# A change to a kernel

A Trainium2 kernel in Tile. Each change is traced through the code before it is run; then its result is given, and at the end why.

## The inputs

From the reference program:

~~~python
D_MODEL = 1024
BATCH = 1
SEQ = 512
DEPTH = 2
DEC_BATCH = 1
DEC_SEQ = 256
PAST_LEN = 128
GRID_W = 64
HEAD_DIM = 64
NA_HEADS = 8
NA_WIDTH = NA_HEADS * HEAD_DIM
NA_WIN_H_MAX = 8
NA_WIN_W = 16
GQA_Q_HEADS = 8
GQA_KV_HEADS = 2
GQA_Q_WIDTH = GQA_Q_HEADS * HEAD_DIM
GQA_KV_WIDTH = GQA_KV_HEADS * HEAD_DIM
ROPE_AXIS_DIM = HEAD_DIM // 2
ROPE_THETA = 10000.0
Q_BLOCK = 128
EPS = 1e-6
IN_SPLITS = (NA_WIDTH, NA_WIDTH, NA_WIDTH, NA_WIDTH,
             GQA_Q_WIDTH, GQA_KV_WIDTH, GQA_KV_WIDTH, GQA_Q_WIDTH,
             D_MODEL, D_MODEL)
D_IN = sum(IN_SPLITS)
kernel_name = "hybrid_natten_gqa_axial_encoder"
_drawn_inputs = setup_inputs
def setup_inputs(seed: int = 0) -> dict:
    key = jax.random.key(seed)
    ks = jax.random.split(key, 16)
    f32 = jnp.float32
    d = D_MODEL
    nrm = lambda k, shape: jax.random.normal(k, shape, dtype=f32)
    return {
        "x_prompt": nrm(ks[0], (BATCH, SEQ, d)),
        "x_sample": nrm(ks[1], (DEC_BATCH, DEC_SEQ, d)),
        "c_prompt": nrm(ks[2], (BATCH, d)),
        "c_sample": nrm(ks[3], (DEC_BATCH, d)),
        "norm_g": 1.0 + 0.02 * nrm(ks[4], (DEPTH, d)),
        "w_ada": nrm(ks[5], (DEPTH, d, 3 * d)) * (0.5 * d ** -0.5),
        "b_ada": 0.01 * nrm(ks[6], (DEPTH, 3 * d)),
        "w_in": nrm(ks[7], (DEPTH, d, D_IN)) * d ** -0.5,
        "b_gate": 0.01 * nrm(ks[8], (DEPTH, 2 * d)),
        "rpb": 0.02 * nrm(ks[9], (DEPTH, NA_HEADS, 2 * NA_WIN_H_MAX - 1, 2 * NA_WIN_W - 1)),
        "q_norm_g": 1.0 + 0.02 * nrm(ks[10], (DEPTH, HEAD_DIM)),
        "k_norm_g": 1.0 + 0.02 * nrm(ks[11], (DEPTH, HEAD_DIM)),
        "w_pa": nrm(ks[12], (DEPTH, NA_WIDTH, d)) * NA_WIDTH ** -0.5,
        "w_pb": nrm(ks[13], (DEPTH, GQA_Q_WIDTH, d)) * GQA_Q_WIDTH ** -0.5,
        "w_out": nrm(ks[14], (DEPTH, d, d)) * d ** -0.5,
        "final_g": 1.0 + 0.02 * nrm(ks[15], (d,)),
    }
def setup_inputs(seed=0):
    import zlib
    import numpy as np
    out = dict(_drawn_inputs(seed))
    spreads = {}
    factors = {'norm_g': 8.0,
     'b_ada': 8.0,
     'b_gate': 8.0,
     'rpb': 8.0,
     'q_norm_g': 8.0,
     'k_norm_g': 8.0,
     'final_g': 2.847}
    for name, (base, spread) in spreads.items():
        noise = np.random.default_rng([zlib.crc32(name.encode()), seed]).standard_normal(out[name].shape)
        drawn = base * np.exp(spread * noise) if base else spread * noise
        out[name] = __import__('jax').numpy.asarray(drawn.astype(out[name].dtype))
    for name, factor in factors.items():
        out[name] = (out[name] * factor).astype(out[name].dtype)
    return out
~~~

## The kernel

This version passes the check below. Parts that the changes do not touch are left out, as marked.

~~~python
from contextlib import ExitStack
import concourse.bass as bass
import concourse.tile as tile
from concourse import mybir
from concourse._compat import with_exitstack
F32 = mybir.dt.float32
F32R = mybir.dt.float32r
BF16 = mybir.dt.bfloat16
I32 = mybir.dt.int32
AF = mybir.ActivationFunctionType
ALU = mybir.AluOpType
AX = mybir.AxisListType
D = 1024
KC = 8
NP = 512
NS = 256
NT = NP + NS
DEPTH = 2
EPS = 1e-6
# ... lines 20 to 26 stand in the diff
    hidp = ctx.enter_context(tc.tile_pool(name="hidp", bufs=1))
    wp = ctx.enter_context(tc.tile_pool(name="wp", bufs=2))
    vp = ctx.enter_context(tc.tile_pool(name="vp", bufs=2))
    genp = ctx.enter_context(tc.tile_pool(name="genp", bufs=1))
    ppool = ctx.enter_context(tc.tile_pool(name="ppool", bufs=4))
    ptp = ctx.enter_context(tc.tile_pool(name="ptp", bufs=2))
    up = ctx.enter_context(tc.tile_pool(name="up", bufs=1))
    bmp = ctx.enter_context(tc.tile_pool(name="bmp", bufs=2))
    smp = ctx.enter_context(tc.tile_pool(name="smp", bufs=6))
    drp = ctx.enter_context(tc.tile_pool(name="drp", bufs=1, space=bass.MemoryType.DRAM))
    ps_acc = ctx.enter_context(tc.tile_pool(name="ps_acc", bufs=3, space=bass.MemoryType.PSUM))
    ps_s = ctx.enter_context(tc.tile_pool(name="ps_s", bufs=2, space=bass.MemoryType.PSUM))
    ps_t = ctx.enter_context(tc.tile_pool(name="ps_t", bufs=2, space=bass.MemoryType.PSUM))
    ps_o = ctx.enter_context(tc.tile_pool(name="ps_o", bufs=1, space=bass.MemoryType.PSUM))
    ident = const.tile([128, 128], F32, name="ident")
    ones = const.tile([128, 128], F32, name="ones")
    masks = const.tile([128, 4, 256], BF16, name="masks")
    vecs = const.tile([128, 120], F32, name="vecs")
    cst = const.tile([128, 160], F32R, name="cst")
    csil = const.tile([128, 3, 16], F32, name="csil")
    ada_sc = const.tile([128, 8, 2], F32, name="ada_sc")
    ada_t = {}
    for l in range(DEPTH):
        for k in ("a", "shift", "gate"):
            ada_t[l, k] = const.tile([128, 8, 2], F32, name=f"ada_{k}{l}")
    bgh = const.tile([128, 32], F32, name="bgh")
    def v_c():
        return vecs[:, 0:16]
    def v_ng(l):
        return vecs[:, 16 + 8 * l:24 + 8 * l]
    def v_bada(l, s):
        o = 32 + 24 * l + 8 * s
        return vecs[:, o:o + 8]
    v_fg = vecs[:, 112:120]
    def pitch(ap):
        return ap.ap[0]
    def mm(out, lhsT, rhs, start, stop):
        T.matmul(out=out, lhsT=lhsT, rhs=rhs, start=start, stop=stop, skip_group_check=True)
    free = [f"g{i}" for i in range(NGEN)]
    owner = {}
    def galloc(shape, dtype, name):
        tag = free.pop(0)
        t = genp.tile(shape, dtype, tag=tag, name=name)
        owner[id(t)] = (tag, t)
        return t
    def gfree(t):
        tag, _ = owner.pop(id(t))
        free.append(tag)
    step_no = [0]
    later = {}
# ... lines 77 to 82 stand in the diff
        for fn in later.pop(step_no[0], []):
            fn()
    def slot_one():
        for fn in slots.pop(0):
            fn()
    def step(fn):
        fn()
        step_no[0] += 1
        run_later()
        if slots:
            credit[0] += rate[0]
            while credit[0] >= 1.0 and slots:
                credit[0] -= 1.0
# ... lines 96 to 101 stand in the diff
            run_later()
    raws = {}
    wts = {}
    n_half = wst.shape[0]
    loaded = [0]
    def w_load(upto):
        while loaded[0] < min(upto, n_half):
            i = loaded[0]
            r = wp.tile([128, 1024], F32, tag="raw", name="raw")
            S.dma_start(out=r, in_=wst[i])
            raws[i] = r
            loaded[0] += 1
    chunk_of = {}
    pos = [0]
    splits = []
    def plan_chunk(name, nh):
        chunk_of[name] = (pos[0], nh)
        for k in range(nh):
            splits.append((name, k))
        pos[0] += nh
    done_split = [0]
    def split_one():
# ... lines 124 to 127 left out
        w_load(i + 1)
        if k == 0:
            wts[name] = (
# ... lines 131 to 133 left out
        hi, lo = wts[name]
        r = raws.pop(i)
        rv = r.rearrange("p (k n) -> p k n", k=4)
        h = hi[:, 4 * k:4 * k + 4, :]
        A.activation(out=h, in_=rv, func=AF.Copy)
        V.tensor_sub(out=lo[:, 4 * k:4 * k + 4, :], in0=rv, in1=h.bitcast(F32))
        done_split[0] += 1
        w_load(i + 3)
    def need_split(name):
        a, n = chunk_of[name]
        while done_split[0] < a + n:
            split_one()
    def ahead(name, at):
        a, n = chunk_of[name]
        nxt = a + n
        if done_split[0] <= nxt + 1 and done_split[0] >= nxt and nxt < len(splits):
            nm = splits[nxt][0]
            nn = chunk_of[nm][1]
            if done_split[0] < nxt + nn:
                split_one()
    hid = {}
    def make_hid(l, xs):
        rb = rms_bc(xs)
        pend = []
        for k in range(KC):
            x = xs[k]
            hi = hidp.tile([128, NT], F32R, tag=f"hh{k}", name=f"hh{k}")
            lo = hidp.tile([128, NT], F32R, tag=f"hl{k}", name=f"hl{k}")
            t1 = galloc([128, NT], F32, "t1")
            for g, (o, n) in enumerate(((0, NP), (NP, NS))):
                V.scalar_tensor_tensor(
                    out=t1[:, o:o + n], in0=x[:, o:o + n], scalar=ada_t[l, "a"][:, k, g:g + 1],
                    in1=rb[g], op0=ALU.mult, op1=ALU.mult)
                A.activation(out=hi[:, o:o + n], in_=t1[:, o:o + n], func=AF.Identity,
                             bias=ada_t[l, "shift"][:, k, g:g + 1])
            pend.append((k, t1, hi, lo))
            if len(pend) > 1:
                hid_lo(l, *pend.pop(0))
            hid[k] = (hi, lo)
        hid_lo(l, *pend.pop(0))
    def hid_lo(l, k, t1, hi, lo):
        for g, (o, n) in enumerate(((0, NP), (NP, NS))):
            V.scalar_tensor_tensor(
                out=lo[:, o:o + n], in0=t1[:, o:o + n], scalar=ada_t[l, "shift"][:, k, g:g + 1],
                in1=hi[:, o:o + n].bitcast(F32), op0=ALU.add, op1=ALU.subtract)
        gfree(t1)
    sq_state = {}
    def sumsq_add(k, x):
        if k == 0:
            a = galloc([128, NT], F32, "ssq")
            sq_state["a"] = a
            A.activation(out=a, in_=x, func=AF.Square)
        else:
            q = galloc([128, NT], F32, "sq")
            A.activation(out=q, in_=x, func=AF.Square)
            V.tensor_add(out=sq_state["a"], in0=sq_state["a"], in1=q)
            gfree(q)
    def newton(x, n):
        y = smp.tile([128, n], F32, tag=f"ny{n}", name="ny", bufs=1)
        a = smp.tile([128, n], F32, tag=f"na{n}", name="na", bufs=1)
        V.tensor_scalar(out=y.bitcast(I32), in0=x.bitcast(I32), scalar1=1, scalar2=None,
# ... lines 195 to 256 stand in the diff
        def mms(out, i, k, st):
            hh, hl = hid[k]
            sl = slice(128 * i, 128 * i + 128)
            mm(out, hh[:, sl], hi[:, k, :], st, False)
            mm(out, hh[:, sl], lo[:, k, :], False, False)
            mm(out, hl[:, sl], hi[:, k, :], False, k == KC - 1)
        if kouter:
            accs = [ps_acc.tile([128, 2, 256], F32, tag="acc", name="acct") for _ in range(3)]
            for k in range(KC):
                def f(k=k):
                    for i in range(6):
                        mms(accs[i // 2][:, i % 2, :], i, k, k == 0 and i % 2 == 0)
                    if k in (2, 4):
                        ahead(name, k)
                step(f)
# ... lines 272 to 275 left out
        for b in range(3):
            for j in range(4):
                def f(b=b, j=j):
                    if j == 0:
                        cur[b] = ps_acc.tile([128, 2, 256], F32, tag="acc", name="acct")
# ... lines 281 to 288 left out
    def feat_chunk(name, src, nk, evac, ksteps=2):
        need_split(name)
        hi, lo = wts.pop(name)
        cur = {}
        per = ksteps
        def mms(out, m, g, k, st):
            xh, xl = src[k]
            sl = slice(0, NP) if g == 0 else slice(NP, NT)
            ms = slice(128 * m, 128 * m + 128)
            mm(out, hi[:, k, ms], xh[:, sl], st, False)
            mm(out, hi[:, k, ms], xl[:, sl], False, False)
            mm(out, lo[:, k, ms], xh[:, sl], False, k == nk - 1)
        cnt = [0]
        for g in range(2):
            for m in range(2):
                kk = per * (1 + g)
                for k0 in range(0, nk, kk):
                    def f(g=g, m=m, k0=k0, kk=kk):
                        if k0 == 0:
                            if g == 0:
                                cur[m, 0] = ps_acc.tile([128, NP], F32, tag="acc", name="accp")
                            elif m == 0:
                                s_ = ps_acc.tile([128, 2, NS], F32, tag="acc", name="accs")
                                cur[0, 1] = s_[:, 0, :]
                                cur[1, 1] = s_[:, 1, :]
                        for k in range(k0, k0 + kk):
                            mms(cur[m, g], m, g, k, k == 0 and (g == 0 or m == 0))
                        if k0 + kk == nk:
                            if g == 0:
                                evac(m, 0, cur[m, 0])
                            elif m == 1:
# ... lines 320 to 326 left out
    def evac_v(v4, b, acc):
        tiles = slice(2 * b, 2 * b + 2)
# ... lines 329 to 334 left out
        src = acc.rearrange("p t (r e d) -> p (t r) e d", e=2, d=64)
        A.activation(out=hi_o, in_=src, func=AF.Copy)
        V.tensor_sub(out=lo_o, in0=src, in1=hi_o.bitcast(F32))
    def evac_q(Q, hp, src, sl, fold=False, scale=0.125):
# ... lines 339 to 346 left out
        for s, a, b in pieces:
            h, lo = Q[p0:p0 + 64, a:b], Q[p1:p1 + 64, a:b]
            if fold and a == 0:
                h = h.rearrange("p (s n) -> p s n", s=2)
                lo = lo.rearrange("p (s n) -> p s n", s=2)
# ... lines 352 to 357 left out
        A.activation(out=h, in_=src[p0:p0 + 64], func=AF.Copy)
        A.activation(out=Kh[p1:p1 + 64, sl], in_=src[p0:p0 + 64], func=AF.Copy)
        V.tensor_sub(out=Kl[p0:p0 + 64, sl], in0=src[p0:p0 + 64], in1=h.bitcast(F32))
        V.tensor_sub(out=Kl[p1:p1 + 64, sl], in0=src[p0:p0 + 64], in1=h.bitcast(F32))
# ... lines 362 to 365 left out
        A.activation(out=tmp[p0:p0 + 64, 0:n], in_=op[p1:p1 + 64, 0:n], func=AF.Copy, scale=0.5)
        V.scalar_tensor_tensor(out=dst[p0:p0 + 64, o:o + n], in0=op[p0:p0 + 64, 0:n], scalar=0.5,
                               in1=tmp[p0:p0 + 64, 0:n], op0=ALU.mult, op1=ALU.add)
    def evac_pt(t):
        h = ptp.tile([128, 2, 256], F32R, tag="pth", name="pth")
        lo = ptp.tile([128, 2, 256], F32R, tag="ptl", name="ptl")
        A.activation(out=h, in_=t, func=AF.Copy)
        V.tensor_sub(out=lo, in0=t, in1=h.bitcast(F32))
        return h, lo
    def bm_build(l, h):
        U = up.tile([128, 1184], F32, tag="u", name="u")
        base = rpb[l, h]
        S.dma_start(out=U[:, 0:473], in_=bass.AP(base.tensor, base.offset + 236, [[15, 16], [1, 8], [1, 473]]))
        S.dma_start(out=U[:, 474:474 + 709], in_=bass.AP(base.tensor, base.offset, [[15, 32], [1, 4], [1, 709]]))
# ... lines 380 to 385 left out
        def add(o, mk, u, r):
# ... lines 387 to 396 left out
    def na_slots(l, h, base, Q, Kh, Kl, v4, dst, on_done, first):
        st = {}
# ... lines 399 to 439 left out
        def trans(w):
# ... lines 441 to 445 left out
            else:
                for q in range(2):
                    blk = 2 * w + q
                    if blk in (0, 3):
                        src = p_of(0, 0 if blk == 0 else 1)
# ... lines 451 to 499 left out
    def gqa_slots(base, h, Q, Kh, Kl, vg, dst, on_done):
        st = {}
# ... lines 502 to 523 left out
        def exps(i):
            sp, ss = st["s", i]
            P = ppool.tile([128, 512], F32, tag="p", name="gp")
            if i < 4:
                A.activation(out=P, in_=sp, func=AF.Exp, bias=ss[:, 0:1], accum_out=ss[:, 2:3])
            else:
                for j in range(2):
                    A.activation(out=P[:, 256 * j:256 * j + 256], in_=sp[:, 256 * j:256 * j + 256], func=AF.Exp,
                                 bias=ss[:, j:j + 1], accum_out=ss[:, 2 + j:3 + j])
            st["p", i] = P
        def norm(i):
            _, ss = st.pop(("s", i))
# ... lines 536 to 539 left out
            for j in range(n):
                V.tensor_scalar(out=P[:, w * j:w * j + w], in0=P[:, w * j:w * j + w],
                                scalar1=ss[:, 4 + j:5 + j], scalar2=None, op0=ALU.mult)
        def trans(half, w):
            t = ps_t.tile([128, 2, 256], F32, tag="t", name="gtp")
            for q in range(2):
                for j in range(2):
                    if half < 2:
                        b = 2 * w + q
                        src = st["p", 2 * half + j][:, 128 * b:128 * b + 128]
                    else:
                        src = st["p", 4][:, 256 * j + 128 * q:256 * j + 128 * q + 128]
                    T.transpose(t[:, q, 128 * j:128 * j + 128], src, ident)
            st["t", half, w] = t
        def ev(half, w):
            st["pt", half, w] = evac_pt(st.pop(("t", half, w)))
        def pv(half):
            o = ps_o.tile([128, NP], F32, tag="o", name="go")
            nb = 4 if half < 2 else 2
            n = 0
            for b in range(nb):
                for pt in st["pt", half, b // 2]:
                    mm(o[:, 0:256], vg[:, (b if half < 2 else 4 + b), vi, :], pt[:, b % 2, :], n == 0, n == 2 * nb - 1)
                    n += 1
            st["o", half] = o
        def ov(half):
            evac_o(dst, hp, st.pop(("o", half)), 256 * half, 256)
        for i, k in enumerate((0, 1, 2, 3, 8)):
# ... lines 568 to 579 left out
        at(10, lambda: ev(1, 1))
        at(11, lambda: pv(1))
        at(12, lambda: ov(1))
        at(12, lambda: trans(2, 0))
        at(13, lambda: ev(2, 0))
        at(14, lambda: pv(2))
        at(15, lambda: ov(2))
        at(9, on_done)
    bms = {}
    slots_abs = []
    def push_slots(upto=None):
        n = len(slots_abs) if upto is None else min(upto, len(slots_abs))
        while pushed[0] < n:
            slots.append(slots_abs[pushed[0]])
            pushed[0] += 1
# ... lines 595 to 602 stand in the diff
        order += [("za", l, 0), ("za", l, 1)]
# ... lines 604 to 621 stand in the diff
    todo = list(order)
    def nxt(name):
        assert todo.pop(0) == name, name
    with tc.manual_schedule():
        A.dma_start(out=vecs, in_=vec)
        A.dma_start(out=ident, in_=eye)
        V.memset(ones, 1.0)
# ... lines 629 to 637 stand in the diff
        V.scalar_tensor_tensor(out=u, in0=th, scalar=1.0, in1=v_c(), op0=ALU.add, op1=ALU.mult)
        V.tensor_scalar(out=cs, in0=u, scalar1=0.5, scalar2=None, op0=ALU.mult)
        c4 = cst[:, 0:32].rearrange("p (k f) -> p k f", f=4)
        csv = cs.rearrange("p (k g) -> p k g", g=2)
# ... lines 642 to 661 stand in the diff
                cell = {}
                def evv(b, acc):
                    if not cell:
                        cell[0] = vp.tile([128, 6, 4, 128], F32R, tag="v", name="v4")
                    evac_v(cell[0], b, acc)
                token_chunk(("va", l, i), evv, kouter)
                v4s[i] = cell[0]
            va(0, True)
            va(1, False)
            oa = {}
            slots_abs.clear()
            pushed[0] = 0
            slot_base = 0
            for p in range(4):
                nxt(("pair", l, p))
                Qs = [galloc([128, NT], F32R, "Q") for _ in range(2)]
                Khs = [galloc([128, NT], F32R, "Kh") for _ in range(2)]
                Kls = [galloc([128, NT], F32R, "Kl") for _ in range(2)]
# ... lines 680 to 686 left out
                feat_chunk(("pair", l, p), hid, KC, evp)
                oa[p] = galloc([128, NT], F32, "oa")
                for hp in range(2):
                    h = 2 * p + hp
                    def dn(hp=hp, Qs=Qs, Khs=Khs, Kls=Kls):
                        gfree(Qs[hp])
                        gfree(Khs[hp])
                        gfree(Kls[hp])
# ... lines 695 to 697 left out
            gn = galloc([128, 4, 64], F32, "gn")
            S.dma_start(out=gn, in_=gain[l].unsqueeze(0).to_broadcast([128, 4, 64]))
            tr = galloc([128, 6, 2, 64], F32, "tr")
            S.dma_start(out=tr, in_=trig)
            tabs = []
            for w in range(2):
                tb = galloc([128, 6, 2, 64], F32, "tab")
                for s in range(2):
                    V.tensor_mul(out=tb[:, :, s, :], in0=tr[:, :, s, :],
                                 in1=gn[:, 2 * w + s].unsqueeze(1).to_broadcast([128, 6, 64]))
                tabs.append(tb)
            gfree(gn)
            gfree(tr)
            GQ = [None] * 8
            GK = []
            def rope_evac(nh, tab, cell, b, acc):
                w = 64 * nh
                src = acc[:, :, 0:w].rearrange("p t (h d) -> p t h d", d=64)
                if not cell:
                    cell["r"] = [galloc([128, 3, 256], F32, "rr") for _ in range(2 if nh == 4 else 1)]
                    cell["ss"] = smp.tile([128, 6, nh], F32, tag=f"qss{nh}", name="qss", bufs=2)
                r, ss = cell["r"], cell["ss"]
                t1 = galloc([128, 2, nh, 64], F32, "rt1")
                t2 = galloc([128, 2, nh, 64], F32, "rt2")
                sq = galloc([128, 2, nh, 64], F32, "rsq")
                A.activation(out=sq, in_=src, func=AF.Square)
                for j in range(2):
                    i = 2 * b + j
                    cb = tab[:, i, 0, :].unsqueeze(1).to_broadcast([128, nh, 64])
                    V.tensor_mul(out=t1[:, j], in0=src[:, j], in1=cb)
                    for e in range(2):
                        sb = tab[:, i, 1, 32 * e:32 * e + 32].unsqueeze(1).to_broadcast([128, nh, 32])
# ... lines 730 to 732 left out
                    dst = r[i // 3][:, i % 3, :] if nh == 4 else r[0][:, i // 2, w * (i % 2):w * (i % 2) + w]
# ... lines 734 to 739 left out
            def rope_finish(nh, cell):
# ... lines 741 to 745 left out
                for i in range(6):
                    w = 64 * nh
                    dst = r[i // 3][:, i % 3, :] if nh == 4 else r[0][:, i // 2, w * (i % 2):w * (i % 2) + w]
# ... lines 749 to 752 left out
            def qb(i):
                nxt(("qb", l, i))
                cell = {}
# ... lines 756 to 778 left out
            cell = {}
            vg = vp.tile([128, 6, 4, 128], F32R, tag="v", name="vg")
            GK = []
            def kv_evac(b, acc):
# ... lines 783 to 785 left out
                src = acc[:, :, 128:256].rearrange("p t (k d) -> p t k d", d=64)
                for e in range(2):
                    hi = bass.AP(base.tensor, base.offset + 192 * e, [pp, [512, 2], [256, 2], [1, 64]])
                    lo = bass.AP(base.tensor, base.offset + 64 + 64 * e, [pp, [512, 2], [256, 2], [1, 64]])
# ... lines 790 to 794 left out
            def ktr():
# ... lines 796 to 803 left out
                for t_ in cell["r"]:
                    gfree(t_)
                for t_ in tabs:
                    gfree(t_)
# ... lines 808 to 811 left out
            def zev(m, o, zt, chunk, ps, g):
                c, n = RNG[g]
                sl = slice(c, c + n)
                k = 2 * chunk + m
                src = o[k]
                if g == 0:
                    zt[m] = galloc([128, NT], F32, "zt")
                z = zt[m]
                A.activation(out=z[:, sl], in_=ps, func=AF.Tanh, scale=0.5)
                V.scalar_tensor_tensor(out=z[:, sl], in0=z[:, sl], scalar=1.0, in1=ps, op0=ALU.add, op1=ALU.mult)
                if g == 1:
                    def fin():
                        hi = galloc([128, NT], F32R, "zh")
                        lo = galloc([128, NT], F32R, "zl")
                        G.tensor_mul(out=z, in0=z, in1=src)
                        gfree(src)
                        o.pop(k)
                        A.activation(out=hi, in_=z, func=AF.Copy)
                        V.tensor_sub(out=lo, in0=z, in1=hi.bitcast(F32))
                        gfree(z)
                        oaz[k] = (hi, lo)
                    defer(1 + 2 * m, fin)
            def zchunk(kind, o, need):
                for i in range(2):
                    nxt((kind, l, i))
                    zt = {}
                    feat_chunk((kind, l, i), hid, KC, lambda m, g, ps: zev(m, o, zt, i, ps, g))
                flush_later()
            while slots and len(slots_abs) - pushed[0] + len(slots) > 0 and slots:
# ... lines 841 to 845 left out
            for h in range(8):
                if h % 2 == 0:
                    pr = h // 2
                    def alloc_ob(pr=pr):
                        ob[pr] = galloc([128, NT], F32, "ob")
                    while len(slots_abs) <= 12 * h:
                        slots_abs.append([])
                    slots_abs[12 * h].insert(0, alloc_ob)
                def gdn(h=h):
                    gfree(GQ[h])
                    if h % 4 == 3:
                        gfree(GK[h // 4][0])
                        gfree(GK[h // 4][1])
                class Lazy:
                    def __init__(self, pr):
                        self.pr = pr
                    def __getitem__(self, ix):
                        return ob[self.pr][ix]
                gqa_slots(12 * h, h, GQ[h], GK[h // 4][0], GK[h // 4][1], vg, Lazy(h // 2), gdn)
            push_slots()
            mrg = {}
            merged = {}
            rate[0] = len(slots) / 60.0
            for br, (gk, pk) in enumerate((("ga", "pa"), ("gb", "pb"))):
                if br == 1:
                    while slots:
                        slot_one()
# ... lines 873 to 882 stand in the diff
                    def gev(m, g, ps):
                        c, n = RNG[g]
                        bc = 16 * l + 8 * br + 2 * i + m
                        if g == 0:
                            ths[m] = galloc([128, NT], F32, "th")
# ... lines 888 to 896 stand in the diff
                        k = 2 * i + m
                        t = ths[m]
                        V.scalar_tensor_tensor(out=t[:, c:c + n], in0=t[:, c:c + n], scalar=1.0, in1=ps,
                                               op0=ALU.add, op1=ALU.mult)
                        if g == 1:
                            if br == 0:
                                mrg[k] = t
                            else:
                                def fin():
                                    a = mrg.pop(k)
                                    G.tensor_add(out=t, in0=t, in1=a)
                                    gfree(a)
                                    if k >= 6:
                                        hi = hidp.tile([128, NT], F32R, tag=f"hh{k}", name="mh")
                                        lo = hidp.tile([128, NT], F32R, tag=f"hl{k}", name="ml")
                                    else:
                                        hi = galloc([128, NT], F32R, "mh")
                                        lo = galloc([128, NT], F32R, "ml")
                                    A.activation(out=hi, in_=t, func=AF.Copy)
                                    V.tensor_sub(out=lo, in0=t, in1=hi.bitcast(F32))
                                    gfree(t)
                                    merged[k] = (hi, lo)
                                defer(1 + m, fin)
                    feat_chunk((pk, l, i), oaz, 4, yev)
                if br == 1:
                    flush_later()
                for hi, lo in oaz.values():
                    gfree(hi)
                    gfree(lo)
            xn_tiles = [vp.tile([128, 4, NT], F32, tag="v", name="xn") for _ in range(2)]
            xn = [xn_tiles[k // 4][:, k % 4, :] for k in range(KC)]
            xdn = drp.tile([D, NT], F32, name=f"xd{l}")
            xsrc = xT if l == 0 else xd
            res = {}
            def ld(k):
                if k < KC:
                    res[k] = galloc([128, NT], F32, "res")
                    S.dma_start(out=res[k], in_=xsrc[128 * k:128 * k + 128, :])
            ld(0)
            ld(1)
            for i in range(4):
                nxt(("wo", l, i))
                def wev(m, g, ps):
                    c, n = RNG[g]
                    k = 2 * i + m
                    V.scalar_tensor_tensor(out=xn[k][:, c:c + n], in0=ps, scalar=ada_t[l, "gate"][:, k, g:g + 1],
                                           in1=res[k][:, c:c + n], op0=ALU.mult, op1=ALU.add)
                    if g == 1:
                        gfree(res.pop(k))
                        sumsq_add(k, xn[k])
                        if l + 1 < DEPTH:
# ... lines 948 to 960 stand in the diff
        for k in range(KC):
            y = galloc([128, NT], F32, "y")
            for g, (c, n) in enumerate(RNG):
                V.scalar_tensor_tensor(out=y[:, c:c + n], in0=xs[k][:, c:c + n], scalar=v_fg[:, k:k + 1],
                                       in1=rb[g], op0=ALU.mult, op1=ALU.mult)
            S.dma_start(out=yT[128 * k:128 * k + 128, :], in_=y)
            gfree(y)
def _layout(inputs):
    import ml_dtypes
    import numpy as np
    f = np.float32
    g = {k: np.asarray(v) for k, v in inputs.items()}
    def to_T(x, rows):
        cols = x.shape[0] // rows
        return x.reshape(rows, cols, D).transpose(1, 0, 2).reshape(rows * cols, D).T
    xT = np.concatenate([to_T(g["x_prompt"][0], 8), to_T(g["x_sample"][0], 4)], axis=1)
    w_in, w_ada = g["w_in"], g["w_ada"]
    offs = np.cumsum([0, 512, 512, 512, 512, 512, 128, 128, 512, 1024, 1024])
    qa, ka, va, za, qb, kb, vb, zb, ga, gb = [slice(offs[i], offs[i + 1]) for i in range(10)]
    perm = np.concatenate([np.arange(0, 16), np.arange(32, 48), np.arange(16, 32), np.arange(48, 64)])
    def halves(w):
        k = w.shape[0] // 512
        return [w[512 * i:512 * i + 512].reshape(4, 128, 256).transpose(1, 0, 2).reshape(128, 1024) for i in range(k)]
    def hperm(w):
        n = w.shape[1] // 64
        return w.reshape(w.shape[0], n, 64)[:, :, perm].reshape(w.shape[0], n * 64)
# ... lines 987 to 1000 stand in the diff
            st += halves(np.concatenate([cols(w, qa, p, 128), cols(w, ka, p, 128)], axis=1))
        for i in range(2):
            st += halves(hperm(cols(w, qb, i)))
        st += halves(np.concatenate([hperm(w[:, kb]), w[:, vb]], axis=1))
        for i in range(2):
            st += halves(cols(w, za, i))
        for i in range(4):
            st += halves(cols(w, ga, i))
# ... lines 1009 to 1030 stand in the diff
    cT = c.reshape(2, 8, 128).transpose(2, 1, 0).reshape(128, 16)
    vec = np.concatenate(
        [cT] + [col(g["norm_g"][l]) for l in range(DEPTH)] + [col(g["b_ada"][l]) for l in range(DEPTH)]
        + [col(g["b_gate"][l]) for l in range(DEPTH)] + [col(g["final_g"])], axis=1)
    par = np.concatenate([perm[32:], perm[:32]])
    gain = np.stack([np.stack([g["q_norm_g"][l][perm], g["q_norm_g"][l][par],
                               g["k_norm_g"][l][perm], g["k_norm_g"][l][par]]) for l in range(DEPTH)])
    inv = f(10000.0) ** (-np.arange(0, 32, 2, dtype=f) / f(32))
    p = np.arange(512)
    s = np.arange(256)
    row = np.concatenate([p % 8, s % 4]).astype(f)
    colv = np.concatenate([p // 8, s // 4]).astype(f)
    ang = np.concatenate([row[:, None] * inv, colv[:, None] * inv], axis=1).astype(f)
    cs, sn = np.cos(ang).astype(f), np.sin(ang).astype(f)
    trig = np.stack([np.concatenate([cs, cs], axis=1), np.concatenate([-sn, sn], axis=1)], axis=1)
    trig = trig.reshape(6, 128, 2, 64).transpose(1, 0, 2, 3)
    NEG = -1e30
    mask = np.full((128, 4, 256), NEG, dtype=f)
    q = np.arange(128)
    key = np.arange(256)
    qc, kc = q // 8, key // 8
    o = kc[None, :] - qc[:, None] - 8
    mask[:, 0][(o >= -8) & (o <= 7)] = 0
    mask[:64, 1, 0:128] = 0
    mask[64:, 1, 128:256] = 0
    for t in range(2):
        cc = 32 * t + q // 4
        c0 = np.clip(cc - 8, 0, 48)
        kk = key // 4
        ok = (kk[None, :] >= c0[:, None]) & (kk[None, :] < c0[:, None] + 16)
        mask[:, 2 + t][ok] = 0
    mask = mask.astype(ml_dtypes.bfloat16)
    r = g["rpb"]
# ... lines 1064 to 1072 stand in the diff
    from concourse.bass_utils import run_bass_kernel_spmd
    arrays = _layout(inputs)
    nc = bacc.Bacc("TRN2", target_bir_lowering=False, num_devices=1, dynamic_dma_scratch_size=1024)
    args = [
        nc.dram_tensor(f"in_{n}", arrays[n].shape, mybir.dt.from_np(arrays[n].dtype), kind="ExternalInput").ap()
        for n in _INS
    ]
    args.append(nc.dram_tensor("out_y", (D, NT), F32, kind="ExternalOutput").ap())
    with tile.TileContext(nc) as tc:
        trunk(tc, *args)
    r = run_bass_kernel_spmd(nc, [{f"in_{n}": arrays[n] for n in _INS}], core_ids=[0])
    y = r.results[0]["out_y"]
    def back(t, rows):
        cols = t.shape[1] // rows
        return np.ascontiguousarray(t.T.reshape(cols, rows, D).transpose(1, 0, 2).reshape(1, rows * cols, D))
    return back(y[:, :NP], 8), back(y[:, NP:], 4)
~~~

## The check

Each version is built for the chip and then run in the instruction-level simulator with its race detector on. The run must end, and the outputs must be finite and agree with the reference within bounds. A version can fail by a data race, a semaphore race, a deadlock, NaN or inf, wrong values, a read of memory that it has not written, or a refusal by the build. The simulator fills memory that was never written with NaN and refuses most reads of bytes that still belong to an earlier tile. Tile gives a tile its slot at its first write; tiles of one tag take their slots in the order in which the code first writes them, while other ready work may be reordered; a deadlock over slots is found when the kernel is built.

## Change 1, to the kernel above

~~~diff
--- before.py
+++ after.py
@@ -20,7 +20,7 @@
 NGEN = 24
 RPB_LEN = 1184
 @with_exitstack
-def trunk(ctx: ExitStack, tc: tile.TileContext, xT, wst, vec, gain, trig, mask, eye, rpb, yT):
+def trunk(ctx: ExitStack, tc: tile.TileContext, xT, wst, wad, vec, gain, trig, mask, eye, rpb, yT):
     nc = tc.nc
     A, V, G, T, S = nc.scalar, nc.vector, nc.gpsimd, nc.tensor, nc.sync
     const = ctx.enter_context(tc.tile_pool(name="const", bufs=1))
@@ -77,6 +77,9 @@
     slots = []
     credit = [0.0]
     rate = [1.0]
+    side = []
+    scredit = [0.0]
+    srate = [0.5]
     def defer(k, fn):
         later.setdefault(step_no[0] + k, []).append(fn)
     def run_later():
@@ -96,6 +99,16 @@
                 slot_one()
         else:
             credit[0] = 0.0
+        if side:
+            scredit[0] += srate[0]
+            while scredit[0] >= 1.0 and side:
+                scredit[0] -= 1.0
+                side_one()
+        else:
+            scredit[0] = 0.0
+    def side_one():
+        for fn in side.pop(0):
+            fn()
     def flush_later():
         while later:
             step_no[0] += 1
@@ -195,62 +208,126 @@
                         op0=ALU.logical_shift_right)
         V.tensor_scalar(out=y.bitcast(I32), in0=y.bitcast(I32), scalar1=-1, scalar2=0x5F3759DF,
                         op0=ALU.mult, op1=ALU.add)
-        for _ in range(4):
-            V.tensor_mul(out=a, in0=y, in1=y)
+        for _ in range(3):
+            V.scalar_tensor_tensor(out=a, in0=y, scalar=-0.5, in1=y, op0=ALU.mult, op1=ALU.mult)
             V.tensor_mul(out=a, in0=a, in1=x)
-            V.tensor_scalar(out=a, in0=a, scalar1=-0.5, scalar2=1.5, op0=ALU.mult, op1=ALU.add)
-            V.tensor_mul(out=y, in0=y, in1=a)
+            V.scalar_tensor_tensor(out=y, in0=a, scalar=1.5, in1=y, op0=ALU.add, op1=ALU.mult)
         return y
+    fill = []
+    def filler(n):
+        for _ in range(n):
+            if fill:
+                for fn in fill.pop(0):
+                    fn()
     def rms_bc(xs):
         acc = sq_state.pop("a")
+        filler(3)
         ps = ps_t.tile([128, 6], F32, tag="t", name="ssps")
         for i in range(6):
             mm(ps[:, i:i + 1], acc[:, 128 * i:128 * i + 128], ones[:, 0:1], i == 0, i == 5)
+        filler(5)
         ms = smp.tile([128, 6], F32, tag="ms", name="ms")
         V.tensor_scalar(out=ms, in0=ps, scalar1=1.0 / D, scalar2=EPS, op0=ALU.mult, op1=ALU.add)
         gfree(acc)
         r = newton(ms, 6)
         dg = galloc([128, 6, 128], F32, "dg")
         rb = [ps_s.tile([128, NP], F32, tag="s", name="rbp"), ps_s.tile([128, NS], F32, tag="s", name="rbs")]
-        for i in range(6):
-            V.tensor_scalar(out=dg[:, i, :], in0=ident, scalar1=r[:, i:i + 1], scalar2=None, op0=ALU.mult)
+        V.tensor_mul(out=dg, in0=ident.unsqueeze(1).to_broadcast([128, 6, 128]),
+                     in1=r.unsqueeze(2).to_broadcast([128, 6, 128]))
+        filler(3)
         for i in range(6):
             o = rb[0][:, 128 * i:128 * i + 128] if i < 4 else rb[1][:, 128 * i - 512:128 * i - 384]
             mm(o, ones, dg[:, i, :], i in (0, 4), i in (3, 5))
         gfree(dg)
         return rb
-    ada_ps = {}
-    def ada_chunk(l, sec, i):
-        name = ("ada", l, sec, i)
-        need_split(name)
-        hi, lo = wts.pop(name)
-        acc = ps_acc.tile([128, 256], F32, tag="acc", name="adap")
-        for k in range(KC):
-            mm(acc, cst[:, 4 * k:4 * k + 128], hi[:, k, :], k == 0, False)
-            mm(acc, cst[:, 4 * k:4 * k + 128], lo[:, k, :], False, k == KC - 1)
+    ada_idx = {}
+    ada_cols = {}
+    def ada_fin(l, sec):
+        key = ("shift", "a", "gate")[sec]
+        dst = ada_t[l, key]
+        cols, n = ada_cols.pop((l, sec))
+        if n == 4:
+            V.tensor_add(out=ada_sc, in0=cols[:, :, 0:2], in1=cols[:, :, 2:4])
+            src = ada_sc
+        else:
+            src = cols[:, :, 0:2]
+        b = v_bada(l, sec).unsqueeze(2).to_broadcast([128, 8, 2])
+        if sec == 0:
+            V.tensor_add(out=dst, in0=src, in1=b)
+            return
+        V.tensor_add(out=ada_sc, in0=src, in1=b)
+        if sec == 1:
+            gg = v_ng(l).unsqueeze(2).to_broadcast([128, 8, 2])
+            V.scalar_tensor_tensor(out=dst, in0=ada_sc, scalar=1.0, in1=gg, op0=ALU.add, op1=ALU.mult)
+        else:
+            V.tensor_scalar(out=dst, in0=ada_sc, scalar1=0.5, scalar2=None, op0=ALU.mult)
+    def ada_rows(l, sec, i, acc, n):
         rows = smp.tile([4, 256], F32, tag="rows", name="rows", bufs=1)
-        A.activation(out=rows, in_=acc[0:4, :], func=AF.Copy)
+        A.activation(out=rows[0:n, :], in_=acc[0:n, :], func=AF.Copy)
+        return rows
+    def ada_col(l, sec, i, rows, n):
         if i == 0:
-            ada_ps[0] = const.tile([128, 8, 4], F32, tag="adacols", name="adacols", bufs=2)
-        cols = ada_ps[0]
+            ada_cols[l, sec] = (const.tile([128, 8, 4], F32, tag="adacols", name="adacols", bufs=2), n)
+        cols = ada_cols[l, sec][0]
         pt = ps_t.tile([128, 2, 4], F32, tag="t", name="adat")
         for m in range(2):
-            T.transpose(pt[:, m, :], rows[:, 128 * m:128 * m + 128], ident[0:4, 0:4])
-        V.tensor_copy(out=cols[:, 2 * i:2 * i + 2, :], in_=pt)
+            T.transpose(pt[:, m, 0:n], rows[0:n, 128 * m:128 * m + 128], ident[0:n, 0:n])
+        V.tensor_copy(out=cols[:, 2 * i:2 * i + 2, 0:n], in_=pt[:, :, 0:n])
         if i == 3:
-            key = ("shift", "a", "gate")[sec]
-            dst = ada_t[l, key]
-            V.tensor_add(out=ada_sc, in0=cols[:, :, 0:2], in1=cols[:, :, 2:4])
-            b = v_bada(l, sec).unsqueeze(2).to_broadcast([128, 8, 2])
-            if sec == 1:
-                V.tensor_add(out=ada_sc, in0=ada_sc, in1=b)
-                gg = v_ng(l).unsqueeze(2).to_broadcast([128, 8, 2])
-                V.scalar_tensor_tensor(out=dst, in0=ada_sc, scalar=1.0, in1=gg, op0=ALU.add, op1=ALU.mult)
-            elif sec == 0:
-                V.tensor_add(out=dst, in0=ada_sc, in1=b)
+            ada_fin(l, sec)
+    def ada_slots(l, sec, split, alloc, free_, ahead_):
+        out = [[] for _ in range(16 + ahead_ + 4)]
+        raw = {}
+        hl = {}
+        cell = {}
+        n = 4 if split else 2
+        def load(k):
+            raw[k] = alloc("raw", [128, 2, 256], F32)
+            S.dma_start(out=raw[k], in_=wad[l, sec, k])
+        def cut(k):
+            h = alloc("hi", [128, 2, 256], F32R)
+            lo = alloc("lo", [128, 2, 256], F32R)
+            A.activation(out=h, in_=raw[k], func=AF.Copy)
+            V.tensor_sub(out=lo, in0=raw[k], in1=h.bitcast(F32))
+            free_(raw.pop(k))
+            hl[k] = (h, lo)
+        def mul(k):
+            i, q = divmod(k, 4)
+            if q == 0:
+                cell[i] = ps_s.tile([128, 256], F32, tag="s", name="adap")
+            acc = cell[i]
+            for j in range(2):
+                kc = 2 * q + j
+                if split:
+                    h, lo = hl[k]
+                    mm(acc, cst[:, 4 * kc:4 * kc + 128], h[:, j, :], kc == 0, False)
+                    mm(acc, cst[:, 4 * kc:4 * kc + 128], lo[:, j, :], False, kc == KC - 1)
+                else:
+                    mm(acc[0:2, :], csil[:, 2, 2 * kc:2 * kc + 2], raw[k][:, j, :], kc == 0, kc == KC - 1)
+            if split:
+                for t in hl.pop(k):
+                    free_(t)
             else:
-                V.tensor_add(out=ada_sc, in0=ada_sc, in1=b)
-                V.tensor_scalar(out=dst, in0=ada_sc, scalar1=0.5, scalar2=None, op0=ALU.mult)
+                free_(raw.pop(k))
+        def rows_(i):
+            cell[i, "r"] = ada_rows(l, sec, i, cell.pop(i), n)
+        def col_(i):
+            ada_col(l, sec, i, cell.pop((i, "r")), n)
+        for k in range(16):
+            out[k].append(lambda k=k: load(k))
+            if split:
+                out[k + ahead_ - 1].append(lambda k=k: cut(k))
+            out[k + ahead_].append(lambda k=k: mul(k))
+            if k % 4 == 3:
+                out[k + ahead_ + 1].append(lambda k=k: rows_(k // 4))
+                out[k + ahead_ + 2].append(lambda k=k: col_(k // 4))
+        return out
+    def pool_alloc(kind, shape, dtype):
+        if kind == "raw":
+            return ppool.tile(shape, dtype, tag="p", name="adaraw")
+        return ptp.tile(shape, dtype, tag="pth" if kind == "hi" else "ptl", name="adasplit")
+    def gen_alloc(kind, shape, dtype):
+        return galloc(shape, dtype, "ada" + kind)
     def token_chunk(name, evac, kouter=False):
         need_split(name)
         hi, lo = wts.pop(name)
@@ -595,8 +672,6 @@
     pushed = [0]
     order = []
     for l in range(DEPTH):
-        if l == 0:
-            order += [("ada", 0, 1, i) for i in range(4)] + [("ada", 0, 0, i) for i in range(4)]
         order += [("va", l, 0), ("va", l, 1)]
         order += [("pair", l, p) for p in range(4)]
         order += [("qb", l, 0), ("qb", l, 1), ("kvb", l)]
@@ -604,18 +679,9 @@
         for i in range(4):
             order += [("ga", l, i), ("pa", l, i)]
         order += [("zb", l, 0), ("zb", l, 1)]
-        if l == 0:
-            order += [("ada", 0, 2, i) for i in range(4)]
-        nl = l + 1
-        ad = [("ada", nl, s, i) for s in (1, 0) for i in range(4)] if nl < DEPTH else []
         for i in range(4):
-            order += [("gb", l, i)] + ad[0:1] + [("pb", l, i)]
-            ad = ad[1:]
-        for i in range(4):
-            order += [("wo", l, i)] + ad[0:1]
-            ad = ad[1:]
-        if nl < DEPTH:
-            order += [("ada", nl, 2, i) for i in range(4)]
+            order += [("gb", l, i), ("pb", l, i)]
+        order += [("wo", l, i) for i in range(4)]
     for nm in order:
         plan_chunk(nm, 1 if nm[0] in ("pa", "pb") else 2)
     assert pos[0] == n_half, (pos[0], n_half)
@@ -629,9 +695,6 @@
         V.memset(cst.bitcast(F32), 0.0)
         xs_tiles = [vp.tile([128, 4, NT], F32, tag="v", name="x0") for _ in range(2)]
         xs = [xs_tiles[k // 4][:, k % 4, :] for k in range(KC)]
-        w_load(2)
-        for i in range(2):
-            A.dma_start(out=xs_tiles[i], in_=xT[512 * i:512 * i + 512].rearrange("(k p) n -> p k n", p=128))
         A.dma_start(out=masks, in_=mask)
         th, u, cs = csil[:, 0], csil[:, 1], csil[:, 2]
         A.activation(out=th, in_=v_c(), func=AF.Tanh, scale=0.5)
@@ -642,20 +705,31 @@
         V.tensor_copy(out=c4[:, :, 0:2], in_=csv)
         V.tensor_sub(out=c4[:, :, 2:4], in0=csv, in1=c4[:, :, 0:2].bitcast(F32))
         V.tensor_scalar(out=bgh, in0=vecs[:, 80:112], scalar1=0.5, scalar2=None, op0=ALU.mult)
-        for s in (1, 0):
-            for i in range(4):
-                nxt(("ada", 0, s, i))
-                ada_chunk(0, s, i)
-                if s == 0:
-                    for k in (2 * i, 2 * i + 1):
-                        sumsq_add(k, xs[k])
+        start = ada_slots(0, 1, False, gen_alloc, gfree, 8)
+        more = ada_slots(0, 0, False, gen_alloc, gfree, 8)
+        for i, sl in enumerate(more):
+            while len(start) <= i + 16:
+                start.append([])
+            start[i + 16] += sl
+        k = 0
+        for i, sl in enumerate(start):
+            for fn in sl:
+                fn()
+            if i == 4:
+                A.dma_start(out=xs_tiles[0], in_=xT[0:512].rearrange("(k p) n -> p k n", p=128))
+            if i == 12:
+                A.dma_start(out=xs_tiles[1], in_=xT[512:1024].rearrange("(k p) n -> p k n", p=128))
+            if i >= 14 and i % 2 == 0 and k < KC:
+                sumsq_add(k, xs[k])
+                k += 1
+        side.extend(ada_slots(0, 2, True, pool_alloc, lambda t: None, 3))
         xd = None
         for l in range(DEPTH):
+            w_load(1)
+            need_split(("va", l, 0))
             make_hid(l, xs)
-            if l:
-                for i in range(4):
-                    nxt(("ada", l, 2, i))
-                    ada_chunk(l, 2, i)
+            while fill:
+                filler(1)
             v4s = {}
             def va(i, kouter):
                 nxt(("va", l, i))
@@ -873,10 +947,10 @@
                     rate[0] = 1.0
                     oaz = {}
                     zchunk("zb", ob, None)
-                    if l == 0:
-                        for i in range(4):
-                            nxt(("ada", 0, 2, i))
-                            ada_chunk(0, 2, i)
+                    if l + 1 < DEPTH:
+                        for s_ in (1, 0):
+                            side.extend(ada_slots(l + 1, s_, True, pool_alloc, lambda t: None, 3))
+                        srate[0] = len(side) / 100.0
                 for i in range(4):
                     nxt((gk, l, i))
                     ths = {}
@@ -888,9 +962,6 @@
                         A.activation(out=ths[m][:, c:c + n], in_=ps, func=AF.Tanh, scale=0.5,
                                      bias=bgh[:, bc:bc + 1])
                     feat_chunk((gk, l, i), hid, KC, gev)
-                    if br == 1 and l + 1 < DEPTH:
-                        nxt(("ada", l + 1, 1, i))
-                        ada_chunk(l + 1, 1, i)
                     nxt((pk, l, i))
                     def yev(m, g, ps):
                         c, n = RNG[g]
@@ -948,13 +1019,16 @@
                             S.dma_start(out=xdn[128 * k:128 * k + 128, :], in_=xn[k])
                         ld(k + 2)
                 feat_chunk(("wo", l, i), merged, KC, wev)
-                if l + 1 < DEPTH:
-                    nxt(("ada", l + 1, 0, i))
-                    ada_chunk(l + 1, 0, i)
             for k, (hi, lo) in merged.items():
                 if k < 6:
                     gfree(hi)
                     gfree(lo)
+            while side:
+                side_one()
+            if l + 1 < DEPTH:
+                fill.extend(ada_slots(l + 1, 2, False, gen_alloc, gfree, 10))
+                for _ in range(10):
+                    filler(1)
             xs = xn
             xd = xdn
         rb = rms_bc(xs)
@@ -987,14 +1061,8 @@
     def cols(w, sl, i, n=256):
         return w[:, sl][:, n * i:n * i + n]
     st = []
-    def ada(l, s, i):
-        st.extend(halves(w_ada[l][:, 1024 * s + 256 * i:1024 * s + 256 * i + 256]))
     for l in range(DEPTH):
         w = w_in[l]
-        if l == 0:
-            for s in (1, 0):
-                for i in range(4):
-                    ada(0, s, i)
         for i in range(2):
             st += halves(cols(w, va, i))
         for p in range(4):
@@ -1009,22 +1077,13 @@
             st += halves(g["w_pa"][l][:, 256 * i:256 * i + 256])
         for i in range(2):
             st += halves(cols(w, zb, i))
-        if l == 0:
-            for i in range(4):
-                ada(0, 2, i)
         for i in range(4):
             st += halves(cols(w, gb, i))
-            if l + 1 < DEPTH:
-                ada(l + 1, 1, i)
             st += halves(g["w_pb"][l][:, 256 * i:256 * i + 256])
         for i in range(4):
             st += halves(g["w_out"][l][:, 256 * i:256 * i + 256])
-            if l + 1 < DEPTH:
-                ada(l + 1, 0, i)
-        if l + 1 < DEPTH:
-            for i in range(4):
-                ada(l + 1, 2, i)
     wst = np.stack(st)
+    wad = w_ada.reshape(DEPTH, 4, 2, 128, 3, 4, 256).transpose(0, 4, 5, 1, 3, 2, 6).reshape(DEPTH, 3, 16, 128, 2, 256)
     def col(v):
         return v.reshape(-1, 128).T
     c = np.stack([g["c_prompt"][0], g["c_sample"][0]])
@@ -1064,9 +1123,9 @@
     flat = r.transpose(0, 1, 3, 2).reshape(DEPTH, 8, 31 * 15)
     rp = np.zeros((DEPTH, 8, RPB_LEN), dtype=f)
     rp[:, :, 820 - 464:820 + 1] = flat[:, :, ::-1]
-    arrays = dict(xT=xT, wst=wst, vec=vec, gain=gain, trig=trig, mask=mask, eye=np.eye(128, dtype=f), rpb=rp)
+    arrays = dict(xT=xT, wst=wst, wad=wad, vec=vec, gain=gain, trig=trig, mask=mask, eye=np.eye(128, dtype=f), rpb=rp)
     return {k: np.ascontiguousarray(v) for k, v in arrays.items()}
-_INS = ["xT", "wst", "vec", "gain", "trig", "mask", "eye", "rpb"]
+_INS = ["xT", "wst", "wad", "vec", "gain", "trig", "mask", "eye", "rpb"]
 def kernel(**inputs):
     import numpy as np
     import concourse.bacc as bacc
~~~

### Trace

1. The hunks in order.
- `trunk` gains the DRAM input `wad`. A `side` queue with credit `scredit` is added, and `step` pops it after `slots`.
- `newton` drops from 4 rounds to 3, with fused operations.
- `rms_bc` gets `filler(3)`, `filler(5)` and `filler(3)`, and one broadcast multiply for `dg`.
- `ada_chunk` becomes `ada_slots`. It uses `ps_s` tag "s", `ps_t` tag "t", smp "rows", const "adacols", and raw tiles from `genp` or from `ppool`/`ptp`.
- `order` and `_layout` lose the ada halves, and `wad` carries them instead.
- The startup runs sections 1 and 0 through `genp`. Section 2 of layer 0 goes to `side`. Layer 1 sections 1 and 0 go to `side` after `zb`. Layer 1 section 2 goes to `fill`.

2. Newton: `a = -0.5*y*y`, then `a*x`, then `y = (a+1.5)*y`. This is the old formula. A start error near 3.4% becomes about 1.7e-3, then about 5e-6, then rounding level. Three rounds are enough for values.

3. Layout of `wad`: the reshape axes are (l, q, j, p, sec, i, n), and the transpose gives (l, sec, i, q, p, j, n), folded to k = 4i+q. `mul` uses `divmod(k, 4)` and `kc = 2 * q + j`, so the rows are 128*kc+p. They match. `csil[:, 2, 2 * kc:2 * kc + 2]` picks both groups of chunk kc, because `cT` is ordered (k, g). For n = 2 only `acc[0:2]`, `rows[0:2]` and `cols[:, :, 0:2]` are written, and `ada_fin` reads only `cols[:, :, 0:2]`. No unwritten byte is read.

4. Is `wst` still in step with `order`? Both lost the same ada entries, and `gb`/`pb` and `wo` keep their sequence, so the assert on `n_half` holds.

5. List lengths: `out` has 16+ahead+4 entries and the largest index is 15+ahead+2. Lambdas bind k by default argument.

6. Startup: `start` grows to 16+28 = 44 entries. Section 1's last `col_` is at 15+8+2 = 25, and section 0's first `rows_` is at 16+3+8+1 = 28, so the single "rows" slot is not held twice. At most about nine raw tiles are live, plus ssq and sq, below 24 tags. Activations at i = 14, 16, ..., 28 read xs tiles after the DMAs issued at i = 4 and i = 12, and Tile's dependencies order them. Here each `cell` tile is freed by `rows_(i)`, which is appended ahead of the next `mul`.

7. Layer 0 `side`: 23 entries at 0.5 per step end by step 46. `va` takes 8+12 steps and a pair 12, so the tail may meet attention work that uses "s", "p", "pth" and "ptl". How many of those tiles attention holds depends on lines that are left out, such as 399 to 439 and 451 to 499. That stays open. The gate vector is finished long before `wo`.

8. Layer 1 sections 1 and 0 on `side`: 46 entries at 0.46 per step take about 100 of the 4*(12+6)+48 = 120 steps, after `slots` is drained. They alone use "s" there. `while side: side_one()` would empty any rest before the layer ends.

9. Layer 1 section 2 through `fill`: `ada_slots(l + 1, 2, False, gen_alloc, gfree, 10)` has 30 entries. Entry e holds load(e), mul(e-10), rows_ for k = e-11 where k%4 = 3, and col_ one entry later. Ten `filler(1)` calls run entries 0 to 9, which are loads only. Ten raw tiles are live, within `genp`.

10. `make_hid(1, xs)` then calls `rms_bc`.
- `filler(3)`: entries 10, 11, 12 run mul(0..2). cell[0] takes "s" slot 0.
- `filler(5)`: entry 13 is mul(3). Entry 14 is rows_(0) then mul(4), so cell[1] opens. Entries 15 to 17 are mul(5..7).
- `dg` is built, and `rb` declares two "s" tiles that are not yet written.
- `filler(3)`: entry 18 is rows_(1), which ends cell[1], then mul(8), whose `q == 0` opens cell[2]. Entries 19 and 20 are mul(9) and mul(10).

Twenty-one entries, 0 to 20, have run. mul(11) is entry 21 and rows_(2) is entry 22.

11. Is cell[2] still live when `rb` is written? Its remaining users are `mm(acc[0:2, :], ...)` of mul(11) and the `ada_rows` activation. The next pop of `fill` is `while fill: filler(1)`, which stands after `make_hid(l, xs)`. So it is live through all of `make_hid`.

12. Slots: `ps_s` has `bufs=2`. cell[2] holds one. `mm(o, ones, dg[:, i, :], ...)` for i = 0..3 writes rb[0] and takes the other. i = 4 is the first write of rb[1] and needs a third.
- cell[2] is released only after mul(11), which is later on the TensorE stream than this very matmul.
- rb[0] is released only after the last `in1=rb[g]` read with g = 0, at k = 7. VectorE reaches k = 1 only after the k = 0, g = 1 instruction, which reads rb[1].

Both releases therefore wait on rb[1].

13. Could a reordering rescue it? mul(11) has its raw tile and does not depend on `rb`, so a free scheduler might lift it. The body stands inside `tc.manual_schedule()`, whose name says the written order is kept. The Trainium skill's PSUM page adds that matmuls start and complete in program order, so TensorE cannot pass the blocked one at run time.

14. Could layer 0 or the final `rms_bc` show the same? In both `fill` is empty, so only the two `rb` tiles are live. The collision is special to layer 1, and the old code took its ada accumulator from `ps_acc`, which never competed with `rb`.

15. Remaining places: `dg` uses broadcast SBUF inputs of [128, 6, 128], all starting at partition 0. "adacols" with two buffers is consumed section by section. Neither adds a fault.

16. Weighing: the values and layouts hold. The layer 0 side tail is uncertain for want of lines. The count of three live "s" tiles in two slots at layer 1 follows from the printed lines and is certain in written order. The forecast is a slot deadlock at rb[1]'s first write, found by the build.

Verdict before the run: it deadlocks (chance of passing: 7 in 100).

### Result

The version deadlocked.

~~~text
DeadlockException: Deadlock detected!
Tile raw_7256 (needed by I-7257, InstDMACopy from kernel.py::124) is waiting for a slot of tag 'raw' (without tag= or offset=, a tile's tag is its name) of pool 'wp' (bufs=2); all of that tag's slots are held by raw_6898, raw_6922.
Tile rbs_7077 (needed by I-7096, InstMatmult from kernel.py::64) is waiting for a slot of tag 's' of pool 'ps_s' (bufs=2); all of that tag's slots are held by adap_7081, rbp_7076.
If the tiles on a line above must be live at the same time, raise bufs= for their tag or give some of them another tag.
  line 1140, in kernel: with tile.TileContext(nc) as tc:
~~~

## Trying a fix

Steps 10 to 12 found this fault: the message's rbs_7077 is rb[1], and the two 's' slots of ps_s are held by rbp_7076 and adap_7081, the open cell[2]. The unsplit accumulator needs a pool that rms_bc never uses; ps_acc is idle then.

~~~diff
--- before.py
+++ after.py
@@ -295,5 +295,6 @@
             i, q = divmod(k, 4)
             if q == 0:
-                cell[i] = ps_s.tile([128, 256], F32, tag="s", name="adap")
+                pool, tag = (ps_s, "s") if split else (ps_acc, "acc")
+                cell[i] = pool.tile([128, 256], F32, tag=tag, name="adap")
             acc = cell[i]
             for j in range(2):
~~~

With the unsplit accumulator in ps_acc, rb[0] and rb[1] have both 's' slots. The startup and fill lists keep at most one or two of three 'acc' slots and end before va(0, True) takes all three. The split side lists stay in ps_s, since token and feature chunks occupy ps_acc. PSUM stays at eight banks. ssps and adat fit two 't' slots. What remains is a later fault that the deadlock hid, or values after three Newton rounds; both look unlikely. Chance of passing: 88 in 100.

The patched version passed the check.

The pass confirms that the build orders the whole program and that the values hold with three Newton rounds; it is a result of the check, and the patched version was not run on a chip. The patch cures the fault and keeps the whole change. At startup, where nothing collided, the unsplit accumulator moves to `ps_acc` as well, which no run tested apart. Popping fewer pieces in the `filler` calls of `rms_bc` would not mend it by itself: entries 14, 18 and 22 each close one accumulator and open the next, so after any entry from 10 to 25 one is still open, and with the ten `filler(1)` calls kept, only a `rms_bc` that pops none, or one that pops through entry 26, before it writes `rb` would leave both 's' slots free.

## Why change 1 failed

The deciding rule, from the message and the code, is that no more tiles of a tag may be live than `bufs`. Before the change the same two `rb` tiles were safe because the ada accumulator came from `ps_acc`. The `raw` line of the message is likely a consequence: the splits that free `wp` slots stand behind the blocked work.

On a chip. The build stops while the instructions are being ordered, so no program exists and nothing reaches a chip.

The trace in hindsight. The forecast was right. Steps 10 to 12 decided it, and their count of entries holds. Step 13 guessed from the name `tc.manual_schedule()` that `mul(11)` would not be lifted ahead; the deadlock settles that it was not. Step 7 left the layer 0 `side` work open because it rested on left-out lines. The patched version still puts that accumulator in "s" and its tiles in "p", "pth" and "ptl", and it passes, so the doubt lapses. The trace did not foresee the waiting `raw` tile of pool `wp`. It named no second fault, and none showed.

To carry over. When work is cut into filler pieces and interleaved with a routine that uses the same tag, count at the first write of each of the routine's tiles, not at its `tile()` call, which filler tile is still open and where its last use is issued. If, under `tc.manual_schedule()`, that use comes only after the routine, its slot must be counted as taken from the filler tile's first write to the end of the routine.
